# A change to a kernel

A Trainium2 kernel in raw Bass. Each change is traced through the code before it is run; then its result is given, and at the end why.

## The inputs

From the reference program:

~~~python
D_MODEL = 2048
BATCH = 1
SEQ = 256
DEPTH = 1
HEAD_DIM = 128
MIX_WIDTH = D_MODEL
N_HEADS = MIX_WIDTH // HEAD_DIM
N_HEADS_MOBA = N_HEADS // 2
N_HEADS_DIL = N_HEADS - N_HEADS_MOBA
W_MOBA = N_HEADS_MOBA * HEAD_DIM
W_DIL = N_HEADS_DIL * HEAD_DIM
QKV_SPLITS = (W_MOBA, 2 * W_MOBA, 3 * W_MOBA, 3 * W_MOBA + W_DIL, 3 * W_MOBA + 2 * W_DIL)
ROT_DIM = HEAD_DIM // 4
ROPE_THETA = 500000.0
MOBA_BLOCK = 256
MOBA_TOPK = 3
MOBA_QCHUNK = 32
DIL_PAIRS = ((128, 1), (512, 4), (2048, 16))
DIL_BLOCK = 128
D_FF = 4 * D_MODEL
CONV_WIDTH = 3
RMS_EPS = 1e-6
SCALE = HEAD_DIM ** -0.5
NEG = -1e30
kernel_name = 'hymba_moba_dilated_convffn_block'
_drawn_inputs = setup_inputs
def setup_inputs(seed: int = 0) -> dict:
    key = jax.random.key(seed)
    ks = jax.random.split(key, 14)
    f32 = jnp.float32
    def nrm(k, shape, scale):
        return jax.random.normal(k, shape, f32) * scale
    def gain(k, n):
        return 1.0 + 0.02 * jax.random.normal(k, (DEPTH, n), f32)
    return {
        'x': jax.random.normal(ks[0], (BATCH, SEQ, D_MODEL), f32),
        'positions': jnp.broadcast_to(jnp.arange(SEQ, dtype=jnp.int32), (BATCH, SEQ)),
        'attn_pre_g': gain(ks[1], D_MODEL),
        'w_qkv': nrm(ks[2], (DEPTH, D_MODEL, 3 * MIX_WIDTH), D_MODEL ** -0.5),
        'moba_out_g': gain(ks[3], W_MOBA),
        'dil_out_g': gain(ks[4], W_DIL),
        'w_o': nrm(ks[5], (DEPTH, MIX_WIDTH, D_MODEL), MIX_WIDTH ** -0.5),
        'attn_post_g': gain(ks[6], D_MODEL),
        'ffn_pre_g': gain(ks[7], D_MODEL),
        'w_gate': nrm(ks[8], (DEPTH, D_MODEL, D_FF), D_MODEL ** -0.5),
        'w_up': nrm(ks[9], (DEPTH, D_MODEL, D_FF), D_MODEL ** -0.5),
        'conv_w': nrm(ks[10], (DEPTH, CONV_WIDTH, D_FF), CONV_WIDTH ** -0.5),
        'conv_b': nrm(ks[11], (DEPTH, D_FF), 0.01),
        'w_down': nrm(ks[12], (DEPTH, D_FF, D_MODEL), D_FF ** -0.5),
        'ffn_post_g': gain(ks[13], D_MODEL),
    }
def setup_inputs(seed=0):
    import zlib
    import numpy as np
    out = dict(_drawn_inputs(seed))
    spreads = {}
    factors = {'moba_out_g': 17.632,
     'dil_out_g': 16.813,
     'attn_post_g': 3.406,
     'ffn_pre_g': 3.417,
     'conv_b': 24.02,
     'ffn_post_g': 16.659}
    for name, (base, spread) in spreads.items():
        noise = np.random.default_rng([zlib.crc32(name.encode()), seed]).standard_normal(out[name].shape)
        drawn = base * np.exp(spread * noise) if base else spread * noise
        out[name] = __import__('jax').numpy.asarray(drawn.astype(out[name].dtype))
    for name, factor in factors.items():
        out[name] = (out[name] * factor).astype(out[name].dtype)
    return out
~~~

## The kernel

This version passes the check below. Parts that the changes do not touch are left out, as marked.

~~~python
from contextlib import ExitStack
import concourse.bass as bass
from concourse import mybir
ALU = mybir.AluOpType
ACT = mybir.ActivationFunctionType
AX_X = mybir.AxisListType.X
F32 = mybir.dt.float32
F32R = mybir.dt.float32r
I32 = mybir.dt.int32
P = 128
SEQ = 256
D = 2048
DFF = 4 * D
DH = 128
HEADS = D // DH
GROUP_HEADS = HEADS // 2
GROUP_W = GROUP_HEADS * DH
TT = SEQ // P
KT = D // P
FT = DFF // P
CHUNK = 512
CT = CHUNK // P
QUADS = HEADS // CT
CHUNKS_PER_GROUP = GROUP_W // CHUNK
UNIT = 1024
RING = 4
CHUNK_UNITS = KT // 2
QUAD_UNITS = 3 * CHUNK_UNITS
OUT_CHUNKS = D // CHUNK
O_START = QUADS * QUAD_UNITS
O_UNITS = OUT_CHUNKS * CHUNK_UNITS
F_START = O_START + O_UNITS
F_ITERS = DFF // CHUNK
F_UNITS = 2 * CHUNK_UNITS
D_START = F_START + F_ITERS * F_UNITS
D_UNITS = 8
D_ITERS = FT // 4
KEYS = 3 * P
SCALE = float(DH) ** -0.5
EPS = 1e-6
ROT = DH // 4
NEG = -1e30
TWO_PI_PARTS = (6.28125, 2029 / 2.0 ** 20, 3.019915981956753e-07)
ROUND_MAGIC = 12582912.0
PI = 3.1415925
def wait_from(eng, sem, value):
    if not isinstance(value, int) or value > 0:
        eng.wait_ge(sem, value)
class Chain:
    def __init__(self, eng, sem):
        self.eng, self.sem, self.base, self.n = eng, sem, 0, 0
    def link(self, ins):
        ins.then_inc(self.sem, 1)
        self.n += 1
    def settle(self):
        self.eng.wait_ge(self.sem, self.base + self.n)
    def mark(self):
        return self.n
    def enter(self, i, first, per_step):
        self.entry = self.base + self.n
        self.base = (i - first) * per_step + self.entry
        self.per_step, self.n = per_step, 0
    def leave(self, steps):
        assert self.n == self.per_step, (self.n, self.per_step)
        self.base, self.n = self.entry + steps * self.per_step, 0
def layer_kernel(nc, x, positions, attn_pre_g, w_qkv, moba_dil_g, w_o, attn_post_g, ffn_pre_g,
                 w_gate, w_up, conv, w_down, ffn_post_g, identity, score_mask, key_count,
                 rope_cols, out):
    with ExitStack() as ctx:
        def sb(name, shape, dt=F32):
            return ctx.enter_context(nc.sbuf_tensor(name, shape, dt))
        def sem(name):
            return ctx.enter_context(nc.semaphore(name))
# ... lines 74 to 80 left out
        ones = sb("ones", [P, P])
# ... lines 82 to 91 left out
        group_bc = sb("group_bc", [P, SEQ])
        minus_half = sb("minus_half", [P, TT])
        sumsq = sb("sumsq", [P, TT])
        var = sb("var", [P, TT])
# ... lines 96 to 102 left out
        KIB = 1024
        ARENA = 81 * KIB
        arena = sb("arena", [P, ARENA // 4])
        arena_at = nc.sbuf_base - ARENA
        plan = {"at": 0}
        def place(name, shape, dt=F32, at=None):
            if at is not None:
                plan["at"] = at
            size = 4
            for n in shape[1:]:
                size *= n
            t = nc.alloc_sbuf_tensor_at(name, shape, dt, offset=arena_at + plan["at"])
            plan["at"] += size
            assert plan["at"] <= ARENA, (name, plan["at"])
            return t
        mixT_hi = place("mixT_hi", [P, KT, SEQ], F32R, at=0)
        mixT_lo = place("mixT_lo", [P, KT, SEQ], F32R)
# ... lines 120 to 122 left out
        V = place("V", [P, TT, CHUNK])
        masked = place("masked", [P, KEYS])
        exps = place("exps", [P, KEYS])
        probs = place("probs", [P, KEYS])
        pT = place("pT", [P, KEYS])
        o_sq = place("o_sq", [P, SEQ])
        shuffled = [place(f"shuffled{s}", [ROT, SEQ]) for s in range(2)]
        mask_t = place("mask_t", [P, 2, KEYS])
        count_t = place("count_t", [P, 2, KEYS])
        row_max = sb("row_max", [P, TT])
# ... lines 133 to 149 left out
        psum = ctx.enter_context(nc.psum_tensor("psum", [P, 8 * CHUNK], F32))
        bank = [psum[:, b * CHUNK:(b + 1) * CHUNK] for b in range(8)]
        Q_BANK, K_BANK, V_BANK, S_BANK, O_BANK = 0, 2, 4, 6, 7
        GATE_BANKS, UP_BANKS = (0, 1, 4, 5), (2, 3, 6, 7)
        SSQ_COL = KEYS
# ... lines 155 to 168 left out
        s_var = sem("var_ready")
# ... lines 170 to 172 left out
        s_bc_copied = sem("broadcast_copied")
# ... lines 174 to 185 left out
        s_exp = sem("exps_ready")
        s_prob = sem("probs_ready")
        s_pT = sem("probs_transposed")
        s_pT_out = sem("pT_evacuated")
        s_pv = sem("pv_done")
        s_o_out = sem("o_evacuated")
        s_ssq = sem("head_sumsq_done")
        s_ssq_read = sem("head_sumsq_read")
        s_mix = sem("mix_ready")
        s_mix_hi = sem("mix_hi_ready")
        s_mix_lo = sem("mix_lo_ready")
# ... lines 197 to 212 left out
        s_store = sem("result_stored")
        s_dve = sem("dve_steps")
        s_pool = sem("pool_steps")
        o_units = ([(c, kp) for c in range(3) for kp in range(CHUNK_UNITS // 2)]
                   + [(c, kp) for c in range(3) for kp in range(CHUNK_UNITS // 2, CHUNK_UNITS)]
                   + [(3, kp) for kp in range(CHUNK_UNITS)])
        o_last = {c: max(m for m, (cc, _) in enumerate(o_units) if cc == c) for c in range(OUT_CHUNKS)}
        ATTEND_AT = (0, 4, 8, 12)
        ATTEND_TAIL = (0, 3, 6, 9)
        TAIL_UNITS = 12
        TAIL_END = TAIL_UNITS + RING - 1
        def q_done(i):
            return i * QUAD_UNITS + CHUNK_UNITS
        def k_done(i):
            return i * QUAD_UNITS + 2 * CHUNK_UNITS
        def v_done(i):
            return i * QUAD_UNITS + 3 * CHUNK_UNITS
        def y_done(c):
            return O_START + o_last[c] + 1
        def gate_done(i):
            return i * F_UNITS + (F_START + CHUNK_UNITS)
        def up_done(i):
            return i * F_UNITS + (F_START + F_UNITS)
        DOWN_DONE = D_START + D_ITERS * D_UNITS
# ... lines 237 to 245 left out
        def _(sp):
            def load(rnd, s, src, parts):
                wait_from(sp, s_lo, 4 * rnd + s - 3)
                dst = stage[s][:, :].rearrange("p (a n) -> p a n", a=parts)
                sp.dma_start(dst, src).then_inc(s_stage[s], 16)
# ... lines 251 to 254 left out
            def load_quad(i):
                for part in range(3):
                    col = (i // CHUNKS_PER_GROUP) * (3 * GROUP_W) + part * GROUP_W \
                        + (i % CHUNKS_PER_GROUP) * CHUNK
                    for kp in range(CHUNK_UNITS):
                        n = part * CHUNK_UNITS + kp
                        load(i * (QUAD_UNITS // RING) + n // RING, n % RING,
                             qkv_rows[:, 2 * kp:2 * kp + 2, bass.ds(col, CHUNK)], 2)
            def load_constants():
                sp.dma_start(cols[:, KT:2 * KT], ffn_pre_g).then_inc(s_const, 16)
                sp.dma_start(cols[:, 2 * KT:3 * KT], moba_dil_g).then_inc(s_const, 16)
                sp.dma_start(conv_c[:, :, :], conv).then_inc(s_const, 16)
                sp.dma_start(mask_t[:, :, :], score_mask.rearrange("g p k -> p g k")).then_inc(s_const, 16)
                sp.dma_start(count_t[:, :, :], key_count.rearrange("g p k -> p g k")).then_inc(s_const, 16)
                sp.dma_start(post_g[:, :], attn_post_g.to_broadcast((P, D))).then_inc(s_gain, 16)
                sp.dma_start(ffn_g[:, :], ffn_post_g.to_broadcast((P, D))).then_inc(s_gain, 16)
# ... lines 271 to 288 left out
            for t in range(TT):
                for c in (0, 2):
                    sp.wait_ge(s_res, t * OUT_CHUNKS + c + 1)
                    sp.dma_start(out_rows[:, t, c * CHUNK:(c + 1) * CHUNK],
                                 y_out[:, t, c * CHUNK:(c + 1) * CHUNK]).then_inc(s_store, 16)
            sp.wait_ge(s_store, 16 * OUT_CHUNKS * TT)
        @block.scalar
        def _(act):
# ... lines 297 to 300 left out
            def high_part(rnd, s):
                act.wait_ge(s_stage[s], 16 * (rnd + 1))
                wait_from(act, s_used, 4 * rnd + s - 3)
                nc.scalar.copy(w_hi[s][:, :], stage[s][:, :]).then_inc(s_hi, 1)
            def residual_high(b, done, gain):
                act.wait_ge(s_xT, done + b + 1)
                for kk in range(2):
                    k = 2 * b + kk
                    nc.scalar.activation(hT_hi[:, k, :], bank[UP_BANKS[b % 4]][:, kk * SEQ:(kk + 1) * SEQ],
                                         ACT.Copy, scale=cols[:, gain + k:gain + k + 1]).then_inc(s_hT_hi, 1)
            def residual_sumsq(t):
                nc.scalar.activation(trash[:, t, :], resid[:, t, :], ACT.Square,
                                     accum_out=sumsq[:, t:t + 1]).then_inc(s_sumsq, 1)
            def attend(i, n, at):
                for h in range(CT):
                    g = i * CT + (h - CT)
                    if n == at[h] + 4:
                        act.wait_ge(s_max, g + 1)
                        for t, (a, b) in enumerate(((0, P), (P, KEYS))):
                            nc.scalar.activation(exps[:, a:b], masked[:, a:b], ACT.Exp, scale=SCALE,
                                                 bias=neg_max[:, t:t + 1]).then_inc(s_exp, 1)
                    if n == at[h] + 6:
                        act.wait_ge(s_pT, g + 1)
                        nc.scalar.copy(pT[:, :], bank[O_BANK][:, 0:KEYS]).then_inc(s_pT_out, 1)
                    if n == at[h] + 7:
                        act.wait_ge(s_pv, g + 1)
                        nc.scalar.copy(oT[:, bass.ds(g, 1), :],
                                       bank[O_BANK][:, 0:SEQ]).then_inc(s_o_out, 1)
                        nc.scalar.activation(o_sq[:, :], bank[O_BANK][:, 0:SEQ],
                                             ACT.Square).then_inc(s_o_out, 1)
            def v_rows(i):
                act.wait_ge(s_used, v_done(i))
                for t in range(TT):
                    nc.scalar.activation(V[:, t, :], bank[V_BANK + t][:, :], ACT.Copy,
                                         scale=rms_row[:, t:t + 1]).then_inc(s_v_out, 1)
            def mix_high(half):
                act.wait_ge(s_mix, (half + 1) * CT)
                nc.scalar.copy(mixT_hi[:, half * CT:(half + 1) * CT, :],
                               oT[:, half * CT:(half + 1) * CT, :]).then_inc(s_mix_hi, 1)
# ... lines 340 to 366 left out
            def y_squares(c, t, b, signal):
                wait_from(act, signal, c * TT + t)
                nc.scalar.activation(chunk_trash[:, :], bank[b][:, :], ACT.Square,
                                     accum_out=y_sumsq[:, t, c:c + 1]).then_inc(signal, 1)
            for m in range(O_UNITS):
                high_part((O_START + m) // RING, m % RING)
                if m == 3:
                    v_rows(QUADS - 1)
                attend(QUADS, m, ATTEND_TAIL)
                if m == TAIL_END:
                    attend(QUADS, m + 1, ATTEND_TAIL)
                    mix_high(2)
                    mix_high(3)
                for c in range(OUT_CHUNKS - 1):
                    if m == min(o_last[c] + 4, O_UNITS - 1):
                        act.wait_ge(s_used, y_done(c))
                        for t in range(TT):
                            y_squares(c, t, 2 * c + t, s_y_sq)
            def high_parts_ahead(n0, n1):
                for n in range(n0, n1):
                    high_part((F_START + n) // RING, n % RING)
# ... lines 388 to 392 left out
            def gate_cross_out(i, n):
                j = n - 11
                if not 0 <= j < CT:
                    return
                act.wait_ge(s_used, gate_done(i))
                if not (isinstance(i, int) and i == 0 and j < 2):
                    act.wait_ge(s_gate_out, i * CT + (j - 1))
                nc.scalar.copy(gate_cross[j % 2][:, :],
                               bank[GATE_BANKS[j]][:, SEQ:2 * SEQ]).then_inc(s_gate_cross, 1)
            def up_cross_out(i, n):
                j = n - 3
                if not 0 <= j < CT:
                    return
                act.wait_ge(s_used, up_done(i))
                if not (isinstance(i, int) and i == 0 and j < 2):
                    act.wait_ge(s_up_sum, i * CT + (j - 1))
                nc.scalar.copy(up_cross[j % 2][:, :],
                               bank[UP_BANKS[j]][:, SEQ:2 * SEQ]).then_inc(s_up_cross, 1)
            def ffn_gelu(i, n):
                j = n - 12
                if not 0 <= j < CT:
                    return
                wait_from(act, s_up_out, i * CT)
                act.wait_ge(s_conv, i * CT + j + 1)
                nc.scalar.activation(act_g[:, j, :], conv_acc[j % 2][:, :],
                                     ACT.Gelu_apprx_tanh).then_inc(s_gelu, 1)
# ... lines 419 to 430 left out
            def ffn(i):
                for n in range(F_UNITS):
                    high_part(i * (F_UNITS // RING) + F_START // RING + n // RING, n % RING)
                    up_cross_out(i - 1, n)
                    gate_cross_out(i, n)
                    ffn_gelu(i, n)
# ... lines 437 to 457 left out
            def down_squares(t, half):
                b = (t * OUT_CHUNKS + 2 * half) * CHUNK
                nc.scalar.activation(square_out[:, 2 * t + half, :], psum[:, b:b + UNIT], ACT.Square,
                                     accum_out=y_sumsq[:, t, half:half + 1]).then_inc(s_d_sq, 1)
# ... lines 462 to 470 left out
            for t in range(TT):
                for c in (1, 3):
                    act.wait_ge(s_res, t * OUT_CHUNKS + c + 1)
                    act.dma_start(out_rows[:, t, c * CHUNK:(c + 1) * CHUNK],
                                  y_out[:, t, c * CHUNK:(c + 1) * CHUNK]).then_inc(s_store, 16)
        @block.gpsimd
        def _(pool):
            chain = Chain(pool, s_pool)
            nc.gpsimd.memset(ones[:, :], 1.0).then_inc(s_ones, 1)
            nc.gpsimd.memset(minus_half[:, :], -0.5).then_inc(s_half, 1)
            pool.wait_ge(s_half, 1)
            def inverse_root(k, dst=rms_row):
                pool.wait_ge(s_var, k + 1)
                nc.gpsimd.tensor_tensor(dst[:, :], var[:, :], minus_half[:, :], ALU.pow).then_inc(s_rms, 1)
            inverse_root(0)
            pool.wait_ge(s_table, 1)
            def rotate(idx, t, h):
                sh = shuffled[h % 2]
                pool.wait_ge(s_shuf, idx + 1)
                chain.link(nc.gpsimd.tensor_tensor(t[0:ROT, h, :], t[0:ROT, h, :], rope_cos[:, :], ALU.mult))
                chain.link(nc.gpsimd.tensor_tensor(sh[:, :], sh[:, :], rope_sin[:, :], ALU.mult))
                chain.settle()
                nc.gpsimd.tensor_tensor(t[0:ROT, h, :], t[0:ROT, h, :], sh[:, :], ALU.add).then_inc(s_rope, 1)
            def rotate_quad(i):
                for part, t in enumerate((qT, kT)):
                    for h in range(CT):
                        rotate(i * (2 * CT) + part * CT + h, t, h)
            rotate_quad(0)
            with pool.Fori(1, QUADS - 1) as i:
                chain.enter(i, 1, 4 * CT)
                rotate_quad(i)
            chain.leave(QUADS - 2)
            inverse_root(1, group_row)
            rotate_quad(QUADS - 1)
            inverse_root(2, group_row)
            inverse_root(3)
            inverse_root(4)
            def scale_gelu(i, j):
                pool.wait_ge(s_gelu, i * CT + j + 1)
                nc.gpsimd.tensor_tensor(act_g[:, j, :], act_g[:, j, :], rms_bc[:, :],
                                        ALU.mult).then_inc(s_gelu_rms, 1)
            pool.wait_ge(s_bc_copied, 4)
            with pool.Fori(0, F_ITERS) as i:
                for j in range(CT):
                    scale_gelu(i, j)
            for t in range(TT):
                pool.wait_ge(s_var, 6 + t)
                nc.gpsimd.tensor_tensor(rms_row[:, t:t + 1], var[:, t:t + 1], minus_half[:, t:t + 1],
                                        ALU.pow).then_inc(s_rms, 1)
        @block.vector
        def _(dve):
            chain = Chain(dve, s_dve)
            def low_part(rnd, s):
                dve.wait_ge(s_hi, 4 * rnd + s + 1)
                wait_from(dve, s_used, 4 * rnd + s - 3)
                nc.vector.tensor_tensor(w_lo[s][:, :], stage[s][:, :], w_hi[s][:, :].bitcast(F32),
                                        ALU.subtract).then_inc(s_lo, 1)
            def residual_low(b, done, gain):
                dve.wait_ge(s_hT_hi, done + 2 * b + 2)
                for kk in range(2):
                    k = 2 * b + kk
                    nc.vector.scalar_tensor_tensor(
                        out=hT_lo[:, k, :], in0=bank[UP_BANKS[b % 4]][:, kk * SEQ:(kk + 1) * SEQ],
                        scalar=cols[:, gain + k:gain + k + 1], in1=hT_hi[:, k, :].bitcast(F32),
                        op0=ALU.mult, op1=ALU.subtract).then_inc(s_hT_lo, 1)
            def mean_square(width):
                nc.vector.tensor_scalar(var[:, :], sumsq[:, :], 1.0 / width, EPS,
                                        ALU.mult, ALU.add).then_inc(s_var, 1)
            def diagonals(k, factor=rms_row):
                dve.wait_ge(s_rms, k + 1)
                for t in range(TT):
                    nc.vector.tensor_scalar(diag[:, t, :], ident[:, :], factor[:, t:t + 1], None,
                                            ALU.mult).then_inc(s_diag, 1)
            def keep_broadcast(k, dst, b):
                dve.wait_ge(s_bc, k + 1)
                nc.vector.tensor_copy(dst[:, :], bank[b][:, 0:SEQ]).then_inc(s_bc_copied, 1)
# ... lines 547 to 565 left out
            nc.vector.tensor_scalar(cos_arg[:, :], cos_arg[:, :], -1.0, 1.5707963267948966,
                                    ALU.mult, ALU.add).then_inc(s_angle, 1)
            dve.wait_ge(s_boot, 16 * 2)
            def sign_sines():
                dve.wait_ge(s_sin, 2)
                nc.vector.tensor_scalar(rope_sin[:, :], rope_sin[:, :], rope_c[:, 1:2], None,
                                        ALU.mult).then_inc(s_table, 1)
            def attend(i, n, at, group):
                for h in range(CT):
                    g = i * CT + (h - CT)
                    if n == at[h] + 4:
                        dve.wait_ge(s_score, g + 1)
                        chain.link(nc.vector.tensor_tensor(masked[:, :], bank[S_BANK][:, 0:KEYS],
                                                           mask_t[:, group, :], ALU.add))
                        chain.settle()
                        for t, (a, b) in enumerate(((0, P), (P, KEYS))):
                            chain.link(nc.vector.tensor_reduce(row_max[:, t:t + 1], masked[:, a:b], AX_X,
                                                               ALU.max))
                        chain.settle()
                        nc.vector.tensor_scalar(neg_max[:, :], row_max[:, :], -SCALE, None,
                                                ALU.mult).then_inc(s_max, 1)
                    if n == at[h] + 5:
                        dve.wait_ge(s_exp, 2 * g + 2)
                        for t, (a, b) in enumerate(((0, P), (P, KEYS))):
                            chain.link(nc.vector.tensor_tensor_reduce(
                                probs[:, a:b], exps[:, a:b],
                                count_t[:, group, a:b],
                                1.0, 0.0, ALU.mult, ALU.add, den[:, t:t + 1]))
                        chain.settle()
                        chain.link(nc.vector.reciprocal(rden[:, :], den[:, :]))
                        chain.settle()
                        for t, (a, b) in enumerate(((0, P), (P, KEYS))):
                            nc.vector.tensor_scalar(probs[:, a:b], probs[:, a:b], rden[:, t:t + 1], None,
                                                    ALU.mult).then_inc(s_prob, 1)
            def take_head(i, part, h):
                t, b, done, left = ((qT, Q_BANK, q_done, s_q_out), (kT, K_BANK, k_done, s_k_out))[part]
                dve.wait_ge(s_used, done(i))
                wait_from(dve, s_score, i * CT + (h - CT + 1)
                          if not (isinstance(i, int) and i == 0) else 0)
                nc.vector.tensor_tensor(t[:, h, :], bank[b + h // 2][:, (h % 2) * SEQ:(h % 2 + 1) * SEQ],
                                        rms_bc[:, :], ALU.mult).then_inc(left, 1)
                dve.wait_ge(left, i * CT + h + 1)
                idx = i * (2 * CT) + part * CT + h
                wait_from(dve, s_rope, idx - 1 if not (isinstance(i, int) and i == 0 and part == 0 and h < 2)
                          else 0)
                nc.vector.tensor_copy(wait_carrier[:, :], t[0:ROT, h, 0:1])
                nc.vector.stream_shuffle(shuffled[h % 2][:, :], t[0:ROT, h, :],
                                         [(c + ROT // 2) % ROT for c in range(ROT)]).then_inc(s_shuf, 1)
            Q_AT, K_AT = (12, 13, 14, 18), (19, 20, 21, 22)
            def group_stats(g):
                dve.wait_ge(s_ssq, (g + 1) * GROUP_HEADS)
                a = SSQ_COL + g * 2 * GROUP_HEADS
                chain.link(nc.vector.tensor_reduce(
                    sumsq[:, :], bank[O_BANK][:, a:a + 2 * GROUP_HEADS].rearrange("p (h t) -> p t h", t=TT),
                    AX_X, ALU.add))
                chain.settle()
                mean_square(GROUP_W)
            def mix_heads(half):
                for k in range(half * CT, (half + 1) * CT):
                    nc.vector.scalar_tensor_tensor(out=oT[:, k, :], in0=oT[:, k, :],
                                                   scalar=cols[:, 2 * KT + k:2 * KT + k + 1],
                                                   in1=group_bc[:, :], op0=ALU.mult,
                                                   op1=ALU.mult).then_inc(s_mix, 1)
            def mix_low(half):
                dve.wait_ge(s_mix_hi, half + 1)
                sl = slice(half * CT, (half + 1) * CT)
                nc.vector.tensor_tensor(mixT_lo[:, sl, :], oT[:, sl, :], mixT_hi[:, sl, :].bitcast(F32),
                                        ALU.subtract).then_inc(s_mix_lo, 1)
            def quad(i):
                first = isinstance(i, int) and i == 0
                last = isinstance(i, int) and i == QUADS - 1
                for n in range(QUAD_UNITS):
                    if first and n < KT // 2:
                        residual_low(n, 0, 0)
                    low_part(i * (QUAD_UNITS // RING) + n // RING, n % RING)
                    if first and n == 5:
                        sign_sines()
                    if first and n == 10:
# ... lines 644 to 647 left out
                    if first and n == 12:
                        keep_broadcast(0, rms_bc, S_BANK)
                        dve.wait_ge(s_bc_copied, 1)
                    if last and n == 0:
                        group_stats(0)
                        diagonals(1, group_row)
                    if last and n == 3:
                        keep_broadcast(1, group_bc, O_BANK)
                        dve.wait_ge(s_bc_copied, 2)
                    if last and n in (7, 10):
                        mix_heads((n - 7) // 3)
                    if last and n in (10, 14):
# ... lines 660 to 674 left out
            def take_y(c, t, k):
                dve.wait_ge(s_y_sq, k + 1)
                nc.vector.tensor_tensor(y_gain[:, t, c * CHUNK:(c + 1) * CHUNK], bank[2 * c + t][:, :],
                                        post_g[:, c * CHUNK:(c + 1) * CHUNK], ALU.mult).then_inc(s_y_out, 1)
            dve.wait_ge(s_gain, 32)
            for m in range(O_UNITS):
                low_part((O_START + m) // RING, m % RING)
                attend(QUADS, m, ATTEND_TAIL, 1)
                if m == TAIL_END:
                    group_stats(1)
                    diagonals(2, group_row)
                    keep_broadcast(2, group_bc, S_BANK)
                    dve.wait_ge(s_bc_copied, 3)
                    mix_heads(2)
                    mix_heads(3)
                    mix_low(2)
                    mix_low(3)
                for c in range(OUT_CHUNKS - 1):
                    if m == min(o_last[c] + 4, O_UNITS - 1):
                        for t in range(TT):
# ... lines 695 to 697 left out
            c = OUT_CHUNKS - 1
            dve.wait_ge(s_y_sq, OUT_CHUNKS * TT)
            chain.link(nc.vector.tensor_reduce(sumsq[:, :], y_sumsq[:, :, :], AX_X, ALU.add))
            chain.settle()
            mean_square(D)
            take_y(c, 0, c * TT)
            dve.wait_ge(s_rms, 4)
            dve.wait_ge(s_y_out, (OUT_CHUNKS - 1) * TT)
            def add_y(c):
                cs = slice(c * CHUNK, (c + 1) * CHUNK)
                for t in range(TT):
                    nc.vector.scalar_tensor_tensor(out=resid[:, t, cs], in0=y_gain[:, t, cs],
                                                   scalar=rms_row[:, t:t + 1], in1=resid[:, t, cs],
                                                   op0=ALU.mult, op1=ALU.add).then_inc(s_resid, 1)
            def take_gate(i, n):
                j = n - 11
# ... lines 714 to 717 left out
                def col(w):
                    return conv_c[:, w, bass.ds(f, 1)]
# ... lines 720 to 776 left out
            def ffn(i):
                for n in range(F_UNITS):
                    low_part(i * (F_UNITS // RING) + F_START // RING + n // RING, n % RING)
                    take_up(i - 1, n)
                    take_gate(i, n)
# ... lines 782 to 786 left out
            def down(i):
                for n in range(D_UNITS):
                    if n % 4 == 0:
                        kk = n // 4
                        dve.wait_ge(s_a_hi, i * 2 + kk + 1)
                        nc.vector.tensor_tensor(a_lo[kk][:, :, :], aT[:, bass.ds(i * 4 + 2 * kk, 2), :],
                                                a_hi[kk][:, :, :].bitcast(F32), ALU.subtract).then_inc(s_a_lo, 1)
                    low_part(i * (D_UNITS // RING) + D_START // RING + n // RING, n % RING)
                    if isinstance(i, int) and i == 0 and n == RING - 1:
                        for j in range(CT):
                            take_up(F_ITERS - 1, 3 + j)
# ... lines 798 to 800 left out
            def take_down(t, half):
                b = (t * OUT_CHUNKS + 2 * half) * CHUNK
                hs = slice(half * UNIT, (half + 1) * UNIT)
                nc.vector.tensor_tensor(y_out[:, t, hs], psum[:, b:b + UNIT], ffn_g[:, hs],
                                        ALU.mult).then_inc(s_d_out, 1)
# ... lines 806 to 826 left out
        def _(pe):
            def transpose_residual(b, b_done):
                if b >= 4:
                    pe.wait_ge(s_hT_lo, b_done + 2 * (b - 4) + 2)
                for kk in range(2):
                    for t in range(TT):
                        k = 2 * b + kk
                        ins = nc.tensor.transpose(bank[UP_BANKS[b % 4]][:, kk * SEQ + t * P:kk * SEQ + (t + 1) * P],
                                                  resid[:, t, k * P:(k + 1) * P], ident[:, :])
                ins.then_inc(s_xT, 1)
            def broadcast(k, b):
                pe.wait_ge(s_diag, (k + 1) * TT)
                for t in range(TT):
                    ins = nc.tensor.matmul(bank[b][:, t * P:(t + 1) * P], ones[:, :], diag[:, t, :],
                                           start=True, stop=True)
                ins.then_inc(s_bc, 1)
            def column_unit(rnd, s, kp, first_bank):
# ... lines 844 to 855 left out
                ins.then_inc(s_used, 1)
            def split_unit(rnd, s, kp, banks):
                pe.wait_ge(s_lo, 4 * rnd + s + 1)
                for kk in range(2):
                    k = 2 * kp + kk
                    for j in range(CT):
                        w = slice(kk * CHUNK + j * P, kk * CHUNK + (j + 1) * P)
                        nc.tensor.matmul(bank[banks[j]][:, :], w_hi[s][:, w], hT[:, k, :, :],
                                         start=(k == 0), stop=False, skip_group_check=True)
                        ins = nc.tensor.matmul(bank[banks[j]][:, SEQ:2 * SEQ], w_lo[s][:, w],
                                               hT_hi[:, k, :], start=False, stop=(k == KT - 1),
                                               skip_group_check=True)
                ins.then_inc(s_used, 1)
            def row_unit(rnd, s, kp, banks, hi, lo, last):
                pe.wait_ge(s_lo, 4 * rnd + s + 1)
                for kk in range(2):
                    k = 2 * kp + kk
                    w = slice(kk * CHUNK, (kk + 1) * CHUNK)
                    for t in range(TT):
                        ts = slice(t * P, (t + 1) * P)
                        o = bank[banks + t][:, :]
                        nc.tensor.matmul(o, lo[:, k, ts], w_hi[s][:, w], start=(k == 0), stop=False,
                                         skip_group_check=True)
                        nc.tensor.matmul(o, hi[:, k, ts], w_lo[s][:, w], start=False, stop=False,
                                         skip_group_check=True)
                        ins = nc.tensor.matmul(o, hi[:, k, ts], w_hi[s][:, w], start=False, stop=last and kk == 1,
                                               skip_group_check=True)
                ins.then_inc(s_used, 1)
            def attend(i, n, at):
                for h in range(CT):
                    g = i * CT + (h - CT)
                    hs = slice(h * DH, (h + 1) * DH)
                    if n == at[h] + 3:
                        pe.wait_ge(s_pT_out, g + 1)
                        pe.wait_ge(s_v_out, i * TT)
                        o = bank[O_BANK]
                        nc.tensor.matmul(o[:, 0:P], V[:, 0, hs], pT[:, 0:P], start=True, stop=True)
                        nc.tensor.matmul(o[:, P:SEQ], V[:, 0, hs], pT[:, P:SEQ], start=True, stop=False)
                        nc.tensor.matmul(o[:, P:SEQ], V[:, 1, hs], pT[:, SEQ:KEYS], start=False,
                                         stop=True).then_inc(s_pv, 1)
                    if n == at[h] + 4:
                        pe.wait_ge(s_o_out, 2 * g + 2)
                        for t in range(TT):
                            ins = nc.tensor.matmul(bank[O_BANK][:, bass.ds(g * 2 + (SSQ_COL + t), 1)],
                                                   o_sq[:, t * P:(t + 1) * P], ones[:, 0:1],
                                                   start=True, stop=True)
                        ins.then_inc(s_ssq, 1)
                for h in range(CT):
                    g = i * CT + (h - CT)
                    if n == at[h]:
                        pe.wait_ge(s_rope, i * (2 * CT) + (h - CT + 1))
                        o = bank[S_BANK]
                        nc.tensor.matmul(o[:, 0:P], qT[:, h, 0:P], kT[:, h, 0:P], start=True, stop=True)
                        nc.tensor.matmul(o[:, P:KEYS], qT[:, h, P:SEQ], kT[:, h, :], start=True,
                                         stop=True).then_inc(s_score, 1)
                    if n == at[h] + 2:
                        pe.wait_ge(s_prob, 2 * g + 2)
                        for j in range(3):
                            ins = nc.tensor.transpose(bank[O_BANK][:, j * P:(j + 1) * P],
                                                      probs[:, j * P:(j + 1) * P], ident[:, :])
                        ins.then_inc(s_pT, 1)
            pe.wait_ge(s_boot, 16 * 2)
            pe.wait_ge(s_ones, 1)
            def quad(i):
                first = isinstance(i, int) and i == 0
                last = isinstance(i, int) and i == QUADS - 1
                for n in range(QUAD_UNITS):
# ... lines 923 to 942 left out
                    if first and n == 9:
                        broadcast(0, S_BANK)
                    if last and n == 0:
                        broadcast(1, O_BANK)
                    if last and n == 2:
                        pe.wait_ge(s_bc_copied, 2)
                    if not first:
                        attend(i, n, ATTEND_AT)
            pe.wait_ge(s_x[0], 16 * TT)
            for b in range(2):
                transpose_residual(b, 0)
            quad(0)
            with pe.Fori(1, QUADS - 1) as i:
                quad(i)
            quad(QUADS - 1)
            pe.wait_ge(s_mix_lo, 2)
            pe.wait_ge(s_q_out, QUADS * CT)
            for m, (c, kp) in enumerate(o_units):
                if m == 4:
                    pe.wait_ge(s_k_out, QUADS * CT)
                if m == 8:
                    pe.wait_ge(s_v_out, QUADS * TT)
                if m == TAIL_UNITS:
                    attend(QUADS, m, ATTEND_TAIL)
                    attend(QUADS, m + 1, ATTEND_TAIL)
                    broadcast(2, S_BANK)
                    pe.wait_ge(s_bc_copied, 3)
                    pe.wait_ge(s_mix_lo, 4)
                row_unit((O_START + m) // RING, m % RING, kp, 2 * c, mixT_hi, mixT_lo, m == o_last[c])
                if m < TAIL_UNITS:
                    attend(QUADS, m, ATTEND_TAIL)
            def transpose_updated(b):
                pe.wait_ge(s_resid, (b // 2 + 1) * TT)
                transpose_residual(b, KT)
            pe.wait_ge(s_y_out, (OUT_CHUNKS - 1) * TT)
            for b in range(2):
                transpose_updated(b)
            def ffn(i):
                first = isinstance(i, int) and i == 0
                for n in range(F_UNITS):
# ... lines 983 to 986 left out
                    if first and n == CHUNK_UNITS:
                        pe.wait_ge(s_hT_lo, 2 * KT)
                        broadcast(3, S_BANK)
                        pe.wait_ge(s_bc_copied, 4)
                    if not first and n == CHUNK_UNITS:
                        pe.wait_ge(s_up_sum, i * CT)
                    split_unit(i * (F_UNITS // RING) + F_START // RING + n // RING, n % RING,
                               n % CHUNK_UNITS, (GATE_BANKS, UP_BANKS)[n // CHUNK_UNITS])
                    if first and n < 6:
                        if n == 0:
                            pe.wait_ge(s_y_out, OUT_CHUNKS * TT)
                        transpose_updated(n + 2)
            ffn(0)
            with pe.Fori(1, F_ITERS) as i:
                ffn(i)
            def down_rows_of(n, t, first):
                kk, half, s, k = n // 4, n % 2, n % RING, (n // 2) % 2
                ts = slice(t * P, (t + 1) * P)
                for a, w in ((a_lo, w_hi), (a_hi, w_lo), (a_hi, w_hi)):
                    for c in range(2):
                        ins = nc.tensor.matmul(
                            bank[t * OUT_CHUNKS + 2 * half + c], a[kk][:, k, ts],
                            w[s][:, c * CHUNK:(c + 1) * CHUNK],
                            start=(first and n < 2 and a is a_lo), stop=False, skip_group_check=True)
                return ins
# ... lines 1012 to 1045 left out
def _columns(v):
    import numpy as np
    return np.ascontiguousarray(np.asarray(v).reshape(-1, P).T)
def _shape_constants():
# ... lines 1050 to 1059 left out
    rope = np.stack([np.tile(freq, 2), np.repeat(np.float32([-1, 1]), half)], axis=1).astype(np.float32)
    return np.eye(P, dtype=np.float32), mask, count.astype(np.float32), rope
def kernel(x, positions, attn_pre_g, w_qkv, moba_out_g, dil_out_g, w_o, attn_post_g,
# ... lines 1063 to 1086 left out
    for name, a in arrays.items():
        a = np.ascontiguousarray(a)
        feeds[f"in_{name}"] = a
        args.append(nc.dram_tensor(f"in_{name}", a.shape, mybir.dt.from_np(a.dtype), kind="ExternalInput").ap())
    args.append(nc.dram_tensor("out", (SEQ, D), F32, kind="ExternalOutput").ap())
# ... lines 1092 to 1095 left out
~~~

## The check

Each version is built for the chip and then run in the instruction-level simulator with its race detector on. The run must end, and the outputs must be finite and agree with the reference within bounds. A version can fail by a data race, a semaphore race, a deadlock, NaN or inf, wrong values, a read of memory that it has not written, or a refusal by the build. The simulator fills memory that was never written with NaN and refuses most reads of bytes that still belong to an earlier tile.

## Change 1, to the kernel above

~~~diff
--- before.py
+++ after.py
@@ -126,6 +126,7 @@
         probs = place("probs", [P, KEYS])
         pT = place("pT", [P, KEYS])
         o_sq = place("o_sq", [P, SEQ])
+        sq_sum = [place(f"sq_sum{g}", [P, SEQ]) for g in range(2)]
         shuffled = [place(f"shuffled{s}", [ROT, SEQ]) for s in range(2)]
         mask_t = place("mask_t", [P, 2, KEYS])
         count_t = place("count_t", [P, 2, KEYS])
@@ -189,8 +190,8 @@
         s_pT_out = sem("pT_evacuated")
         s_pv = sem("pv_done")
         s_o_out = sem("o_evacuated")
-        s_ssq = sem("head_sumsq_done")
-        s_ssq_read = sem("head_sumsq_read")
+        s_sq_sum = sem("squares_added")
+        s_ssq = sem("group_sumsq_done")
         s_mix = sem("mix_ready")
         s_mix_hi = sem("mix_hi_ready")
         s_mix_lo = sem("mix_lo_ready")
@@ -213,14 +214,15 @@
         s_store = sem("result_stored")
         s_dve = sem("dve_steps")
         s_pool = sem("pool_steps")
-        o_units = ([(c, kp) for c in range(3) for kp in range(CHUNK_UNITS // 2)]
-                   + [(c, kp) for c in range(3) for kp in range(CHUNK_UNITS // 2, CHUNK_UNITS)]
-                   + [(3, kp) for kp in range(CHUNK_UNITS)])
+        HALF = CHUNK_UNITS // 2
+        o_units = ([(c, kp) for c in range(OUT_CHUNKS) for kp in range(HALF)]
+                   + [(c, kp) for c in range(OUT_CHUNKS) for kp in range(HALF, CHUNK_UNITS)])
         o_last = {c: max(m for m, (cc, _) in enumerate(o_units) if cc == c) for c in range(OUT_CHUNKS)}
         ATTEND_AT = (0, 4, 8, 12)
-        ATTEND_TAIL = (0, 3, 6, 9)
-        TAIL_UNITS = 12
-        TAIL_END = TAIL_UNITS + RING - 1
+        ATTEND_TAIL = (-4, -1, 2, 4)
+        GROUP_AT = 10
+        LAST_CHUNK_AT = (OUT_CHUNKS - 1) * HALF
+        GROUP_B_AT = OUT_CHUNKS * HALF
         def q_done(i):
             return i * QUAD_UNITS + CHUNK_UNITS
         def k_done(i):
@@ -319,13 +321,14 @@
                         for t, (a, b) in enumerate(((0, P), (P, KEYS))):
                             nc.scalar.activation(exps[:, a:b], masked[:, a:b], ACT.Exp, scale=SCALE,
                                                  bias=neg_max[:, t:t + 1]).then_inc(s_exp, 1)
-                    if n == at[h] + 6:
+                    if n == at[h] + 7:
                         act.wait_ge(s_pT, g + 1)
                         nc.scalar.copy(pT[:, :], bank[O_BANK][:, 0:KEYS]).then_inc(s_pT_out, 1)
-                    if n == at[h] + 7:
+                    if n == at[h] + 8:
                         act.wait_ge(s_pv, g + 1)
                         nc.scalar.copy(oT[:, bass.ds(g, 1), :],
                                        bank[O_BANK][:, 0:SEQ]).then_inc(s_o_out, 1)
+                        act.wait_ge(s_sq_sum, g + 2)
                         nc.scalar.activation(o_sq[:, :], bank[O_BANK][:, 0:SEQ],
                                              ACT.Square).then_inc(s_o_out, 1)
             def v_rows(i):
@@ -373,10 +376,8 @@
                 if m == 3:
                     v_rows(QUADS - 1)
                 attend(QUADS, m, ATTEND_TAIL)
-                if m == TAIL_END:
-                    attend(QUADS, m + 1, ATTEND_TAIL)
-                    mix_high(2)
-                    mix_high(3)
+                if m in (GROUP_AT + 6, GROUP_AT + 7):
+                    mix_high(m - GROUP_AT - 4)
                 for c in range(OUT_CHUNKS - 1):
                     if m == min(o_last[c] + 4, O_UNITS - 1):
                         act.wait_ge(s_used, y_done(c))
@@ -478,6 +479,9 @@
             chain = Chain(pool, s_pool)
             nc.gpsimd.memset(ones[:, :], 1.0).then_inc(s_ones, 1)
             nc.gpsimd.memset(minus_half[:, :], -0.5).then_inc(s_half, 1)
+            nc.gpsimd.memset(sq_sum[0][:, :], 0.0).then_inc(s_sq_sum, 1)
+            nc.gpsimd.memset(sq_sum[1][:, :], 0.0).then_inc(s_sq_sum, 1)
+            pool.wait_ge(s_sq_sum, 2)
             pool.wait_ge(s_half, 1)
             def inverse_root(k, dst=rms_row):
                 pool.wait_ge(s_var, k + 1)
@@ -491,17 +495,29 @@
                 chain.link(nc.gpsimd.tensor_tensor(sh[:, :], sh[:, :], rope_sin[:, :], ALU.mult))
                 chain.settle()
                 nc.gpsimd.tensor_tensor(t[0:ROT, h, :], t[0:ROT, h, :], sh[:, :], ALU.add).then_inc(s_rope, 1)
-            def rotate_quad(i):
+            def add_squares(i, h, group):
+                g = i * CT + (h - CT)
+                pool.wait_ge(s_o_out, 2 * g + 2)
+                pool.wait_ge(s_sq_sum, g + 2)
+                nc.gpsimd.tensor_tensor(sq_sum[group][:, :], sq_sum[group][:, :], o_sq[:, :],
+                                        ALU.add).then_inc(s_sq_sum, 1)
+            def rotate_quad(i, group):
                 for part, t in enumerate((qT, kT)):
                     for h in range(CT):
+                        if group is not None and part == 0 and h in (0, 1):
+                            add_squares(i, h, group)
                         rotate(i * (2 * CT) + part * CT + h, t, h)
-            rotate_quad(0)
+                        if group is not None and part == 0 and h in (2, 3):
+                            add_squares(i, h, group)
+            rotate_quad(0, None)
             with pool.Fori(1, QUADS - 1) as i:
                 chain.enter(i, 1, 4 * CT)
-                rotate_quad(i)
+                rotate_quad(i, 0)
             chain.leave(QUADS - 2)
             inverse_root(1, group_row)
-            rotate_quad(QUADS - 1)
+            rotate_quad(QUADS - 1, 1)
+            for h in range(CT):
+                add_squares(QUADS, h, 1)
             inverse_root(2, group_row)
             inverse_root(3)
             inverse_root(4)
@@ -613,13 +629,9 @@
                                          [(c + ROT // 2) % ROT for c in range(ROT)]).then_inc(s_shuf, 1)
             Q_AT, K_AT = (12, 13, 14, 18), (19, 20, 21, 22)
             def group_stats(g):
-                dve.wait_ge(s_ssq, (g + 1) * GROUP_HEADS)
-                a = SSQ_COL + g * 2 * GROUP_HEADS
-                chain.link(nc.vector.tensor_reduce(
-                    sumsq[:, :], bank[O_BANK][:, a:a + 2 * GROUP_HEADS].rearrange("p (h t) -> p t h", t=TT),
-                    AX_X, ALU.add))
-                chain.settle()
-                mean_square(GROUP_W)
+                dve.wait_ge(s_ssq, g + 1)
+                nc.vector.tensor_scalar(var[:, :], bank[O_BANK][:, SSQ_COL:SSQ_COL + TT], 1.0 / GROUP_W, EPS,
+                                        ALU.mult, ALU.add).then_inc(s_var, 1)
             def mix_heads(half):
                 for k in range(half * CT, (half + 1) * CT):
                     nc.vector.scalar_tensor_tensor(out=oT[:, k, :], in0=oT[:, k, :],
@@ -637,6 +649,9 @@
                 for n in range(QUAD_UNITS):
                     if first and n < KT // 2:
                         residual_low(n, 0, 0)
+                    if last and n == 6:
+                        keep_broadcast(1, group_bc, O_BANK)
+                        dve.wait_ge(s_bc_copied, 2)
                     low_part(i * (QUAD_UNITS // RING) + n // RING, n % RING)
                     if first and n == 5:
                         sign_sines()
@@ -648,12 +663,9 @@
                     if first and n == 12:
                         keep_broadcast(0, rms_bc, S_BANK)
                         dve.wait_ge(s_bc_copied, 1)
-                    if last and n == 0:
+                    if last and n == 4:
                         group_stats(0)
                         diagonals(1, group_row)
-                    if last and n == 3:
-                        keep_broadcast(1, group_bc, O_BANK)
-                        dve.wait_ge(s_bc_copied, 2)
                     if last and n in (7, 10):
                         mix_heads((n - 7) // 3)
                     if last and n in (10, 14):
@@ -678,17 +690,18 @@
                                         post_g[:, c * CHUNK:(c + 1) * CHUNK], ALU.mult).then_inc(s_y_out, 1)
             dve.wait_ge(s_gain, 32)
             for m in range(O_UNITS):
+                if m == GROUP_AT + 5:
+                    keep_broadcast(2, group_bc, S_BANK)
+                    dve.wait_ge(s_bc_copied, 3)
                 low_part((O_START + m) // RING, m % RING)
                 attend(QUADS, m, ATTEND_TAIL, 1)
-                if m == TAIL_END:
+                if m == GROUP_AT + 4:
                     group_stats(1)
                     diagonals(2, group_row)
-                    keep_broadcast(2, group_bc, S_BANK)
-                    dve.wait_ge(s_bc_copied, 3)
-                    mix_heads(2)
-                    mix_heads(3)
-                    mix_low(2)
-                    mix_low(3)
+                if m in (GROUP_AT + 5, GROUP_AT + 6):
+                    mix_heads(m - GROUP_AT - 3)
+                if m in (GROUP_AT + 6, GROUP_AT + 7):
+                    mix_low(m - GROUP_AT - 4)
                 for c in range(OUT_CHUNKS - 1):
                     if m == min(o_last[c] + 4, O_UNITS - 1):
                         for t in range(TT):
@@ -881,11 +894,18 @@
                         ins = nc.tensor.matmul(o, hi[:, k, ts], w_hi[s][:, w], start=False, stop=last and kk == 1,
                                                skip_group_check=True)
                 ins.then_inc(s_used, 1)
+            def group_squares(g):
+                pe.wait_ge(s_sq_sum, (g + 1) * GROUP_HEADS + 2)
+                for t in range(TT):
+                    ins = nc.tensor.matmul(bank[O_BANK][:, SSQ_COL + t:SSQ_COL + t + 1],
+                                           sq_sum[g][:, t * P:(t + 1) * P], ones[:, 0:1],
+                                           start=True, stop=True)
+                ins.then_inc(s_ssq, 1)
             def attend(i, n, at):
                 for h in range(CT):
                     g = i * CT + (h - CT)
                     hs = slice(h * DH, (h + 1) * DH)
-                    if n == at[h] + 3:
+                    if n == at[h] + 4:
                         pe.wait_ge(s_pT_out, g + 1)
                         pe.wait_ge(s_v_out, i * TT)
                         o = bank[O_BANK]
@@ -893,13 +913,8 @@
                         nc.tensor.matmul(o[:, P:SEQ], V[:, 0, hs], pT[:, P:SEQ], start=True, stop=False)
                         nc.tensor.matmul(o[:, P:SEQ], V[:, 1, hs], pT[:, SEQ:KEYS], start=False,
                                          stop=True).then_inc(s_pv, 1)
-                    if n == at[h] + 4:
+                    if n == at[h] + 5:
                         pe.wait_ge(s_o_out, 2 * g + 2)
-                        for t in range(TT):
-                            ins = nc.tensor.matmul(bank[O_BANK][:, bass.ds(g * 2 + (SSQ_COL + t), 1)],
-                                                   o_sq[:, t * P:(t + 1) * P], ones[:, 0:1],
-                                                   start=True, stop=True)
-                        ins.then_inc(s_ssq, 1)
                 for h in range(CT):
                     g = i * CT + (h - CT)
                     if n == at[h]:
@@ -908,7 +923,7 @@
                         nc.tensor.matmul(o[:, 0:P], qT[:, h, 0:P], kT[:, h, 0:P], start=True, stop=True)
                         nc.tensor.matmul(o[:, P:KEYS], qT[:, h, P:SEQ], kT[:, h, :], start=True,
                                          stop=True).then_inc(s_score, 1)
-                    if n == at[h] + 2:
+                    if n == at[h] + 3:
                         pe.wait_ge(s_prob, 2 * g + 2)
                         for j in range(3):
                             ins = nc.tensor.transpose(bank[O_BANK][:, j * P:(j + 1) * P],
@@ -943,11 +958,15 @@
                     if first and n == 9:
                         broadcast(0, S_BANK)
                     if last and n == 0:
+                        group_squares(0)
+                    if last and n == 2:
                         broadcast(1, O_BANK)
-                    if last and n == 2:
+                    if last and n == 3:
                         pe.wait_ge(s_bc_copied, 2)
                     if not first:
                         attend(i, n, ATTEND_AT)
+                    if last:
+                        attend(QUADS, n - QUAD_UNITS, ATTEND_TAIL)
             pe.wait_ge(s_x[0], 16 * TT)
             for b in range(2):
                 transpose_residual(b, 0)
@@ -962,15 +981,18 @@
                     pe.wait_ge(s_k_out, QUADS * CT)
                 if m == 8:
                     pe.wait_ge(s_v_out, QUADS * TT)
-                if m == TAIL_UNITS:
-                    attend(QUADS, m, ATTEND_TAIL)
-                    attend(QUADS, m + 1, ATTEND_TAIL)
+                if m == GROUP_B_AT:
+                    pe.wait_ge(s_mix_lo, 3)
+                if m == GROUP_B_AT + HALF // 2:
+                    pe.wait_ge(s_mix_lo, 4)
+                if m == LAST_CHUNK_AT:
+                    pe.wait_ge(s_bc_copied, 3)
+                row_unit((O_START + m) // RING, m % RING, kp, 2 * c, mixT_hi, mixT_lo, m == o_last[c])
+                attend(QUADS, m, ATTEND_TAIL)
+                if m == GROUP_AT:
+                    group_squares(1)
+                if m == GROUP_AT + 1:
                     broadcast(2, S_BANK)
-                    pe.wait_ge(s_bc_copied, 3)
-                    pe.wait_ge(s_mix_lo, 4)
-                row_unit((O_START + m) // RING, m % RING, kp, 2 * c, mixT_hi, mixT_lo, m == o_last[c])
-                if m < TAIL_UNITS:
-                    attend(QUADS, m, ATTEND_TAIL)
             def transpose_updated(b):
                 pe.wait_ge(s_resid, (b // 2 + 1) * TT)
                 transpose_residual(b, KT)
~~~

### Trace

1. Hunks in order.
   - New `sq_sum[0..1]`, 1 KiB per partition each, placed after `o_sq`. `shuffled`, `mask_t` and `count_t` move up 2 KiB.
   - `s_sq_sum` replaces `s_ssq_read`. `s_ssq` now counts groups.
   - `o_units` becomes two halves over four chunks. `ATTEND_TAIL` is (-4, -1, 2, 4), with new unit marks.
   - ScalarE: the `pT` copy moves to +7, the `oT`/`o_sq` copies to +8 with a wait on `s_sq_sum`, and `mix_high` to m=16, 17.
   - GpSimd: two memsets, and `add_squares` among the rotations.
   - VectorE: `group_stats` reads two PSUM columns; the group work moves.
   - TensorE: `group_squares`. In `attend`, the transposes move to +3, pv to +4 and the `s_o_out` wait to +5. The tail starts inside the last quad.

2. Space. The visible placements after the omitted lines are V 4, masked/exps/probs/pT 6, o_sq 1, shuffled 2, mask and count 6 KiB, after 32 KiB of mixT. Lines 120 to 122 are left out, so the total cannot be formed; growth is 2 KiB against an 81 KiB arena. Later overlays of the arena are also left out.

3. Who initialises `sq_sum`? Both memsets increment `s_sq_sum`, and `pool.wait_ge(s_sq_sum, 2)` follows. Each add waits `g + 2`, so add g follows memset and add g-1. GpSimd reads only SBUF (`o_sq`), which is legal.

4. `o_sq` reuse: can ScalarE overwrite it before the add? Square g waits `s_sq_sum >= g + 2`, which is add g-1 complete. TensorE no longer reads `o_sq`. Closed.

5. Middle trip, quad i=2 (g=4..7). Scores come at n=0,4,8,12, transposes at 3,7,11,15, pv at 4,8,12,16, and the `s_o_out` wait at 5,9,13,17. ScalarE's copy for h=3 is at n=20, whose `high_part` needs units through 16; TensorE stands after unit 17. GpSimd's add for h=3 follows the rotation of q3 and precedes k0. VectorE's k2 at n=21 needs k0 rotated, hence ScalarE n=20, which is reachable. No cycle.

6. Last quad. `group_squares(0)` at n=0 waits 10, that is adds 0..7, all in the Fori trips. VectorE at n=4 reads the columns and makes the diagonals; its `low_part(4)` needs only unit 0. TensorE waits for them at n=2. `keep_broadcast` stands before `low_part(6)`, which VectorE reaches with units 0..2, and TensorE waits at n=3 before the transposes in bank 7. Closed, no deadlock.

7. Tail, TensorE, in m. Scores at -4,-1,2,4; transposes at -1,2,5,7; pv at 0,3,6,8; `s_o_out` waits at 1,4,7,9. VectorE: masked at 0,3,6,8; probs at 1,4,7,9. ScalarE: exp at 0,3,6,8; `pT` at 3,6,9,11; `oT` at 4,7,10,12. At m=-1 TensorE waits for VectorE m=1, whose `low_part` needs only units through quad n=21. At m=4 it waits for ScalarE m=7, whose `high_part` needs units through 3. Both progress.

8. S_BANK: does the score of h=3 (m=4) overwrite scores that VectorE still reads for h=2 (m=6)? At m=4 TensorE's first loop waits `s_o_out >= 2 * 13 + 2`, from ScalarE m=7. ScalarE issues that after its m=6 wait `s_max >= 15`, which follows VectorE's settled read of h=2. Closed by that chain.

9. `probs`: VectorE rewrites it for every head. Does each rewrite follow the previous head's transposes? For h=0 to 1 at m=-1, the second loop issues the transposes of h=0 and then the score of h=1, so VectorE's wait chain on `s_score` covers the read. At m=2 the same holds for h=1 to 2.

10. For h=2 to 3 the spacing is 2, not 3. The score of h=3 is at m=4, the transposes of h=2 at m=5. So `s_score >= 16` comes before those transposes and says nothing about them. What else does VectorE wait for before writing `probs` for g=15 at m=9?
    - `low_part` at m=9: rnd 26, s 1, `s_used >= 102`. O_START is 96, so 102 is met by unit m=5. TensorE issues `row_unit` first and `attend(QUADS, 5)` after it, so the transposes follow that increment.
    - `s_hi` for unit 9: ScalarE's `high_part(9)` has the same `s_used` bound and precedes the m=9 wait on `s_pT >= 15`.
    - `s_exp >= 32`: ScalarE m=8, waiting `s_max >= 16`, from VectorE m=8, from `s_score >= 16` at TensorE m=4. ScalarE's `s_o_out` of h=1 at m=7 depends on TensorE m=3.
    - The y-chunk work starts at `o_last[0] + 4` = 23, so it adds no wait here.

11. None of these follows the m=5 transposes of g=14. These read `probs` after `s_prob >= 30` (VectorE m=7). VectorE may go on through m=8 and reach `tensor_tensor_reduce(probs[:, a:b], ...)` at m=9 with unit 5 counted but the three reads not done. The Trainium skill's architecture page says engines run in parallel and synchronise only through semaphores. This is an unordered write after read in SBUF, found whatever the timing.

12. Other buffers of the squeeze. `exps` for h=3: ScalarE waits `s_max >= 16`, after VectorE's settled products for h=2. `masked` for h=3 at VectorE m=8: exp of h=2 was waited for at m=7. `pT` for h=3 is written at ScalarE m=11 after `s_pT >= 16`; those transposes follow pv h=2 in TensorE order. O_BANK at m=7: the `s_o_out` wait of h=2 is in the first loop, before the transposes.

13. Group B. `group_squares(1)` at m=10 waits 18, adds through g=15, from ScalarE m=12, whose `high_part` needs units through 8. VectorE m=14 needs units through 10, and TensorE waits for the diagonals after unit 11. `s_bc_copied >= 3` precedes chunk 3 at m=12, so banks 6 and 7 are free. `s_mix_lo` 3 and 4 are awaited at m=16 and 18, from VectorE m=16 and 17. Closed.

14. Weighing: the forecast is a data race on `probs` between TensorE's transposes of g=14 and VectorE's write of g=15. The shortened last gap in `ATTEND_TAIL`, with the transposes moved to +3, took away the ordering that the score signal gave. No deadlock or wrong operand was found ahead of it; values would likely still be right in a given run.

Verdict before the run: it fails with a data race (chance of passing: 7 in 100).

### Result

The version failed with a data race.

~~~text
RaceCondition: Single-core race (core 0)
WRITE(probs_57) without proper synchronization with prior op READ(probs_57) which is PE instruction #2147, but this WRITE is only synchronized with PE instructions through #2146.
Prior Instruction I-5764 :  PE Matmult wait:S[probs_ready]>=30 out=[dt.float32@psum_set+3584:[[4096, 128], [1, 128]]] in=[dt.float32@ident_set:[[128, 128], [1, 128]], dt.float32@probs_57_set:[[384, 128], [1, 128]]] start_tensor_calc=True stop_tensor_calc=True is_transpose=True tile_size=(128, 128) tile_position=(0, 0) 
Current Instruction I-2927 : DVE TENSOR_TENSOR_REDUCE wait:S[exps_ready]>=32 out=[dt.float32@probs_57_set:[[384, 128], [1, 128]], dt.float32@den_set:[[2, 128], [1, 1]]] in=[dt.float32@exps_56_set:[[384, 128], [1, 128]], dt.float32@count_t_65_set+384:[[768, 128], [1, 128]], 0, 1] isa_opcode=174 verify=True op_name=TENSOR_TENSOR_REDUCE rd1_en=True subdim=0 shape=CustomDveShape.TTSS imm2=0.0 row=1 perf_max=0 stateful=False 
~~~

## Trying a fix

Steps 9 to 11 of the trace found this fault. PE #2147 (`probs_ready` >= 30) is the first transpose of g=14, and the DVE write behind `exps_ready` >= 32 is the product of g=15. VectorE needs `s_pT >= g` before it rewrites `probs` where the spacing is 2.

~~~diff
--- before.py
+++ after.py
@@ -603,4 +603,5 @@
                     if n == at[h] + 5:
                         dve.wait_ge(s_exp, 2 * g + 2)
+                        wait_from(dve, s_pT, g)
                         for t, (a, b) in enumerate(((0, P), (P, KEYS))):
                             chain.link(nc.vector.tensor_tensor_reduce(
~~~

For g=15 the wait asks for 15 transpose groups, so the reads of g=14 precede the write. TensorE issues them at m=5 and needs only VectorE m=7 for them, before the new wait at m=9, so no cycle arises. In the loop quads the transposes already precede the next score. The wait for g=0 asks for 0 from a register and should pass. The main risk is a hidden fault, such as left-out arena overlays shifted by 2 KiB. Chance of passing: 82 in 100.

The patched version passed the check.

The run confirms that the wait orders the rewrite of `probs` and brings no deadlock or hidden fault in the simulator; the patched version was not run on a chip. The patch cures the fault and keeps the shortened tail. For heads spaced 3 or 4 units apart the wait repeats an existing order. The forecast's "needs only VectorE m=7" is too narrow: TensorE must first pass its m=4 wait for ScalarE m=7, which also precedes VectorE m=9.

## Why change 1 failed

The deciding rule, from the Trainium skill's architecture overview, is that engines order only through semaphores and that unsynchronised access to one memory is a real hazard. The passing kernel used (0, 3, 6, 9) and `at[h] + 2`, so each score signal came after the previous head's transposes and protected `probs` without a wait of its own. A chip could therefore transpose overwritten probabilities; whether it does is not run.

The trace in hindsight. Steps 9 to 11 decided it, and the message confirms the pair, the heads and the boundary. The pass of the patched version bears out, for the simulator and with the added wait in place, what steps 6 and 13 (no deadlock) and step 12 (the other buffers) closed. Step 2 could not form the arena total, and step 5 relied on the unit order inside left-out `quad` lines; the pass shows that the arena held the total and that no deadlock arose. Step 14's guess that values would likely stay right is not run.

To carry over. When pipeline offsets or spacings of a software-pipelined head loop change, recheck at the narrowest gap that each reused tile's last read still precedes a signal the next writer waits on; a count on an earlier instruction of the reading engine does not cover a later read.
